# A change to a kernel

A Trainium2 kernel in raw Bass. Each change is traced through the code before it is run; then its result is given, and at the end why.

## The inputs

From the reference program:

~~~python
D_MODEL = 2048
BATCH = 1
SEQ = 512
DEPTH = 1
CTX_LEN = 256
GRID_W = 64
EPS = 1e-6
MIX_W = D_MODEL
HY_W = D_MODEL // 4
MLA_HEADS = 8
MLA_DN = 128
MLA_DR = 64
MLA_DV = 128
MLA_W = MLA_HEADS * MLA_DV
Q_RANK = D_MODEL // 4
KV_RANK = D_MODEL // 8
POOL_W = D_MODEL // 4
POOL_WINDOWS = (2, 4, 8, 16)
N_POOL_GROUPS = len(POOL_WINDOWS)
POOL_GROUP = POOL_W // N_POOL_GROUPS
SHORT_CONV = 3
FILTER_EMB = 33
FILTER_BANDS = (FILTER_EMB - 1) // 2
FILTER_HIDDEN = 64
DECAY_TARGET = 1e-2
FAST_DECAY = 0.3
SLOW_DECAY = 1.5
ROPE_BASE = 10000.0
Q_BLOCK = 128
ATTN_SCALE = (MLA_DN + MLA_DR) ** -0.5
OFF_HY = 0
OFF_HY_G = OFF_HY + 3 * HY_W
OFF_Q = OFF_HY_G + HY_W
OFF_KV = OFF_Q + Q_RANK
OFF_KR = OFF_KV + KV_RANK
OFF_MLA_G = OFF_KR + MLA_DR
OFF_POOL = OFF_MLA_G + MLA_W
OFF_POOL_G = OFF_POOL + POOL_W
N_IN = OFF_POOL_G + POOL_W
kernel_name = "hybrid_hyena_mla_pool_prefix_dit"
~~~

The reference program's inputs, by name, type and shape:

~~~text
x: float32 [1, 512, 2048]
c: float32 [1, 2048]
ctx: float32 [1, 256, 2048]
c_ctx: float32 [2048]
norm_g: float32 [1, 2048]
w_ada: float32 [1, 2048, 6144]
b_ada: float32 [1, 6144]
w_in: float32 [1, 2048, 4928]
hy_conv_w: float32 [1, 3, 1536]
hy_conv_b: float32 [1, 1536]
hf_w1: float32 [1, 33, 64]
hf_b1: float32 [1, 64]
hf_freq: float32 [1, 64]
hf_w2: float32 [1, 64, 64]
hf_b2: float32 [1, 64]
hf_w3: float32 [1, 64, 2048]
hy_bias: float32 [1, 2, 512]
q_norm_g: float32 [1, 512]
w_uq: float32 [1, 512, 1536]
kv_norm_g: float32 [1, 256]
w_ukv: float32 [1, 256, 2048]
w_pool: float32 [1, 4, 128, 128]
pool_scale: float32 [1, 512]
w_out: float32 [1, 2048, 2048]
final_norm_g: float32 [2048]
~~~

## The kernel

This version passes the check below. Parts that the changes do not touch are left out, as marked.

~~~python
import math
from contextlib import ExitStack
import numpy as np
import concourse.bass as bass
from concourse import mybir
F32 = mybir.dt.float32
F32R = mybir.dt.float32r
ALU = mybir.AluOpType
ACT = mybir.ActivationFunctionType
AX = mybir.AxisListType
P = 128
D = 2048
# ... lines 13 to 18 left out
SCALE = (DN + DR) ** -0.5
HF = L // 2
P_BSH, P_BSC, P_NG = 0, 16, 32
P_CW, P_CB, P_HB, P_QG, P_KG, P_PS = 48, 84, 96, 104, 108, 110
N_PAR = 114
T_POOL, T_Q = 13, 17
U_KV = 21 * L
U_COLS = U_KV + 3 * LK
A_TILES = 7
A_BANKS = (0, 1, 2, 3, 4, 6)
B_GROUPS = 16
CH = 4
KW = 3
TF, TC = (4, 20), (9, 25)
NEIGHBOURS = (2, 2, 8, 8, 10, 10, 18, 19, 26, 26, 30, 34)
# ... lines 34 to 42 stand in the diff
    (7, 0), (6, 0), (4, 0), (2, 0), (2, 1), (7, 1), (6, 1), (4, 1), (5, 0), (5, 1), (3, 0), (3, 1)) for c in range(2)]
BANKS = {1: (0, 2), 2: (0, 2), 7: (4, 0), 4: (4, 0), 6: (6, 2), 5: (6, 2), 3: (6, 2)}
SIDES = (1, 7, 6, 4, 2, 5, 3)
PLACE = {1: 0, 7: 1, 6: 2, 4: 3, 2: 0, 5: 0, 3: 3}
ENDS = ((2, 0), (3, 0), (0, 0), (1, 0), (0, 1), (1, 1), (2, 1), (3, 1), (2, 2), (3, 2), (2, 3), (3, 3), (0, 2), (1, 2), (0, 3), (1, 3))
LAST_TOKENS = (2, 3, 0, 1)
def chunk_of(u, b, c):
    return CHUNKS.index((u, b, c))
# ... lines 51 to 57 stand in the diff
PI_MAX = 3.1415925
def backbone(nc, mem, t, out):
    U, UG, at = mem["U"], mem["UG"], mem["at"]
    ident, ones, eps = mem["ident"], mem["ones"], mem["eps"]
    with ExitStack() as ctx:
        def alloc(name, cols, dt=F32):
            return ctx.enter_context(nc.sbuf_tensor(name, [P, cols], dt))
        def sem(name):
# ... lines 66 to 68 left out
        par, comb = first_in[:, 2 * KT + 131:2 * KT + 131 + N_PAR], first_in[:, 2 * KT + 131 + N_PAR:]
        mod, scale_bias = alloc("mod", 4 * KT), alloc("scale_bias", KT)
        nrm, small, shift_cols = alloc("nrm", 8), alloc("hy_small", 8), alloc("shift_cols", 10)
        psum = ctx.enter_context(nc.psum_tensor("pp", [P, 8, 512], F32))
        ps = [psum[:, i, :] for i in range(8)]
        AW = A_TILES * P
        FREE = 43.75
        h_hi, h_lo = at("h_hi", FREE, KT * L, F32R), at("h_lo", FREE + 16, KT * L, F32R)
        wb_hi = at("w_hi", FREE + 32, 2 * 1024, F32R)
        wb_raw, wb_lo = at("w_raw", FREE + 36, KW * 1024), at("w_lo", FREE + 36, KW * 1024, F32R)
        TAB, TMP = FREE + 42, FREE + 54
        c_in_place, tmp, rstd, rstd_c = at("c_raw", TAB, KT * LC), at("h_tmp", TAB + 8, 2 * LK), at("rstd", TAB + 11, L), at("rstd_c", TMP, LC)
# ... lines 81 to 87 stand in the diff
        c_hi, c_lo = at("hc_hi", 38.5, 2 * LC, F32R), at("hc_lo", FREE + 29, 2 * LC, F32R)
        wa_hi, wa_lo = at("wa_hi", 32, 2 * AW, F32R), at("wa_lo", 35.5, 2 * 6 * P, F32R)
        late_gates, gates_out = at("late_gates", 35, 2 * L), nc.dram_tensor("late_gates_out", [P, 2 * L], F32, kind="Internal").ap()
        fwd_hi, fwd_raw, fwd_lo = at("fwd_hi", TAB, 1536, F32R), at("fwd_raw", TAB + 4, 1536), at("fwd_lo", TAB + 4, 1536, F32R)
        inv_hi, inv_raw, inv_lo = at("inv_hi", TAB + 3, L, F32R), at("inv_raw", TAB + 7, L), at("inv_lo", TAB + 7, L, F32R)
        by_time = [at(f"y_by_time{x}", p, L) for x, p in enumerate((TAB + 8, TAB + 10))]
        last_hi, last_raw, last_lo = at("last_hi", 42.75, 256, F32R), at("last_raw", 43.25, 256), at("last_lo", 43.25, 256, F32R)
        T = at("temps", TMP, 5 * L)
# ... lines 96 to 98 left out
        steps_ = at("filter_steps", FREE, 4 * L)
# ... lines 100 to 107 left out
        head_raw, wh_lo_, wh_hi_ = at("wh_raw", FREE, 2560), at("wh_lo", FREE + 5, 2560, F32R), at("wh_hi", FREE + 16, 2560, F32R)
        q_hi, q_lo = at("q_hi", FREE + 10, 2 * L, F32R), at("q_lo", FREE + 12, 2 * L, F32R)
        qr = at("q_rope", FREE + 14, 2 * L, F32R)
        k_hi, k_lo = at("k_hi", FREE + 21, 2 * LK, F32R), at("k_lo", FREE + 24, 2 * LK, F32R)
        v_hi, v_lo = at("v_hi", FREE + 27, 6 * 256, F32R), at("v_lo", FREE + 30, 6 * 256, F32R)
        pt_hi, pt_lo = at("pt_hi", FREE + 33, 6 * L, F32R), at("pt_lo", TAB + 10, 6 * L, F32R)
# ... lines 114 to 117 left out
        side_places = ((33, 37), (TAB, TAB + 4), (FREE + 33, FREE + 37), (FREE + 25, FREE + 29))
        side_hi = [at(f"side_hi{i}", p[0], 2048, F32R) for i, p in enumerate(side_places)]
        side_lo = [at(f"side_lo{i}", p[1], 2048, F32R) for i, p in enumerate(side_places)]
        wo_places = (FREE, FREE + 5, FREE + 10, FREE + 21)
        wo_raw = [at(f"wo_raw{i}", p, 2048) for i, p in enumerate(wo_places)]
        wo_low_ = [at(f"wo_lo{i}", p, 2048, F32R) for i, p in enumerate(wo_places)]
        wo_high_ = [at("wo_hi0", 19, 2048, F32R), at("wo_hi1", FREE + 16, 2048, F32R), at("wo_hi2", 29, 2048, F32R)]
# ... lines 125 to 127 left out
        product7 = [[at(f"product7_{b}{t}", p, L) for t, p in enumerate(x)] for b, x in enumerate(((FREE + 14, FREE + 15), (FREE + 41, 42.5)))]
        part6 = [at(f"part6_{t}", p, L) for t, p in enumerate((FREE + 9, FREE + 20))]
# ... lines 130 to 144 left out
        def w_sum(u, b, c):
            return w_sums[4 * SUMS.index(u) + 2 * b + c, :, :]
# ... lines 147 to 150 left out
        def wa_raw(j):
            return (wa_first if j < EARLY else wa_raw_)[:, (j % 2) * AW:(j % 2 + 1) * AW]
# ... lines 153 to 202 left out
        k_swapped, q_swapped = U[:, 9 * L:10 * L], at("q_swapped", FREE + 39, L)
# ... lines 204 to 208 left out
        pool_hi = [at(f"pool_hi{g}", p, L, F32R) for g, p in enumerate((FREE + 39, 42.5, FREE + 40, FREE + 41))]
        pool_lo = [at(f"pool_lo{g}", 16 + T_POOL + g, L, F32R) for g in range(4)]
        wp_hi, wp_lo = at("w_pool_hi", FREE + 4, 4 * P, F32R), at("w_pool_lo", TMP + 4, 4 * P, F32R)
# ... lines 212 to 238 left out
        ada_mm, rows_done, comb_mm = sem("ada_mm"), sem("rows_done"), sem("comb_mm")
        mod_done, mod_scale, first_x_in, scaled = sem("mod_done"), sem("mod_scale"), sem("first_x_in"), sem("scaled")
# ... lines 241 to 245 left out
        tab_in, hf_in, feat_in = sem("tab_in"), sem("half_in"), sem("feat_in")
        kr_part, kr_added = sem("k_rope_part"), sem("k_rope_added")
# ... lines 248 to 282 left out
        mix_hi, mix_lo, gate_out = sem("mix_hi"), sem("mix_lo"), sem("gate_out")
        wo_hi, wo_lo, wo_mm = sem("wo_hi_done"), sem("wo_lo_done"), sem("wo_mm")
        res_done, osq_done, fin_done, stored = sem("y_done_o"), sem("sq_done_o"), sem("fin_done"), sem("stored")
        row_sum, row_scale, gained, fin_act = sem("row_sum"), sem("row_scale_done"), sem("gained"), sem("fin_act")
        def x_there(eng, k):
            if k == 0:
                eng.wait_ge(first_x_in, 16)
            else:
# ... lines 291 to 297 stand in the diff
        def chunk_done(eng, n):
            if n % 4 == 3:
                eng.wait_ge(tile_mm, 2 * (n // 4) + 2)
            else:
                eng.wait_ge(mmc_done, 3 * (n // 4) + n % 4 + 1)
        block = ctx.enter_context(nc.Block())
        @block.sync
        def _(eng):
# ... lines 306 to 315 left out
            def load_ada(b):
                if b >= 3:
                    eng.wait_ge(ada_mm, b - 2)
                dst, src = (ada[b % 3][:, 0:2048], t["w_scale"][b]) if b < EARLY else (ada[b % 3][:], t["w_ada"][b - EARLY])
                eng.dma_start(dst, src).then_inc(ada_in[b % 3], 16)
            def load_wa(j):
                if j >= 2:
                    eng.wait_ge(wa_lo_done, j - 1)
                if j >= EARLY + 2:
# ... lines 325 to 331 stand in the diff
            load_ada(1)
# ... lines 333 to 341 stand in the diff
                if j in X_STEPS:
                    load_x(X_STEPS.index(j))
            def swap_rows(dst, src):
                eng.dma_start(dst[0::2, :], src[1::2, :]).then_inc(swap_in, 16)
                eng.dma_start(dst[1::2, :], src[0::2, :]).then_inc(swap_in, 16)
            def swap_queries(p):
                eng.wait_ge(qr_copy, p + 1)
                if p:
# ... lines 350 to 359 left out
            eng.wait_ge(ada_mm, KT - 1)
# ... lines 361 to 369 left out
            for n in range(KW, 4 * B_GROUPS):
# ... lines 371 to 396 left out
                if 0 <= k < KT:
                    if k >= 2:
                        eng.wait_ge(row_sums, KT + k - 1)
                    elif k == 0:
# ... lines 401 to 438 left out
            def load_out(n):
# ... lines 440 to 442 left out
                if u in SUMS:
                    eng.wait_ge(sum_in[SUMS.index(u)], 128)
# ... lines 445 to 466 left out
            for i, tok in enumerate(LAST_TOKENS):
                left = y_left[:, 2 * tok * L:2 * (tok + 1) * L]
                rows = slice(tok * P, (tok + 1) * P)
                if i < 3:
                    for b in (2, 3):
                        eng.wait_ge(fin_done, 2 * i + b - 1)
                        eng.dma_start(out[rows, b * L:(b + 1) * L], y_block(tok, b)).then_inc(stored, 16)
                    eng.wait_ge(fin_act, 2 * i + 2)
                    eng.dma_start(out[rows, 0:1024], left).then_inc(stored, 16)
                else:
                    eng.wait_ge(fin_done, 7)
                    eng.dma_start(out[rows, 1024:1536], y_block(tok, 2)).then_inc(stored, 16)
                    eng.wait_ge(fin_act, 7)
                    eng.dma_start(out[rows, 0:L], left[:, 0:L]).then_inc(stored, 16)
                    eng.wait_ge(fin_done, 8)
                    eng.dma_start(out[rows, 1536:D], y_block(tok, 3)).then_inc(stored, 16)
            eng.wait_ge(stored, 208)
        @block.gpsimd
        def _(eng):
# ... lines 486 to 490 left out
            def sum_transfer(i):
# ... lines 492 to 495 left out
                elif u in (5, 7):
# ... lines 497 to 516 left out
            for o in range(2):
# ... lines 518 to 528 left out
                for i, slot in enumerate(SUM_SLOTS):
# ... lines 530 to 546 left out
            for g in range(4):
# ... lines 548 to 565 left out
                if g in SUM_POOLS:
                    sum_transfer(len(SUM_SLOTS) + SUM_POOLS.index(g))
            chunk_done(eng, 4 * B_GROUPS - 2)
            eng.wait_ge(sum_mm, 5)
            for g in (1, 2, 3, 0):
                if g == 0:
                    for i, n in enumerate(SUM_STEPS):
                        eng.wait_ge(s_mm, n)
                        sum_transfer(len(SUM_SLOTS) + len(SUM_POOLS) + i)
# ... lines 575 to 589 left out
            def gains(*blocks):
                for tok, b in blocks:
# ... lines 592 to 611 left out
            for u in (5, 3):
                for c in range(2):
                    side(u, c)
            eng.wait_ge(gain_in, 32 + 16)
            gains((2, 0), (3, 0), (0, 0), (1, 0), (0, 1), (1, 1))
            right(1, (2, 3))
            right(1, (0, 1))
            gains((2, 1), (3, 1), (2, 2), (3, 2), (2, 3), (3, 3), (0, 2), (1, 2))
# ... lines 620 to 625 stand in the diff
                x_there(eng, j)
                if j >= 2:
                    eng.wait_ge(mmA_done, j - 1)
                eng.wait_ge(mod_scale, j + 1)
                eng.activation(a_hi[:, s * L:(s + 1) * L], x_tile(j), ACT.Copy, scale=mod[:, 4 * j + 2:4 * j + 3]).then_inc(a_hi_done, 1)
                c_there(eng, j)
                eng.activation(lane(c_hi, s, LC, LC), c_tile(j), ACT.Copy, scale=mod[:, 4 * j + 3:4 * j + 4]).then_inc(a_hi_done, 1)
            def token_square(k):
# ... lines 634 to 643 left out
                eng.activation(tmp[:, s * LK + L:(s + 1) * LK], c_tile(k), ACT.Square).then_inc(csq, 1)
            def token_root(r):
                eng.wait_ge(sum_mm, 2)
                eng.activation(tmp[:, r * LC:(r + 1) * LC], ps[7][:, r * LC:(r + 1) * LC], ACT.Sqrt, bias=eps[:, 0:1], scale=1.0 / D).then_inc(root_done, 1)
            def tokens(k):
                if k >= KT - 3:
                    eng.wait_ge(mmA_done, KT + 2)
                eng.wait_ge(scaled, k + 1)
# ... lines 652 to 674 stand in the diff
                    eng.wait_ge(mmA_done, j - 1)
                eng.activation(lane(wa_hi, j % 2, AW - DR, AW), wa_raw(j)[:, 0:AW - DR], ACT.Copy).then_inc(wa_hi_done, 1)
            eng.wait_ge(cond_in, 16)
            eng.activation(silu_c[:], cond, ACT.Silu).then_inc(silu_done, 1)
            eng.wait_ge(silu_done, 1)
            eng.wait_ge(const, 3)
            eng.activation(spread[:].rearrange("p (k r) -> p k r", r=32)[:, :, 0:2],
                           silu_c[:].rearrange("p (k r) -> p k r", r=2), ACT.Copy).then_inc(silu_done, 1)
            def sine(layer):
# ... lines 684 to 703 stand in the diff
                    eng.activation(nrm[:, 0:1], eps[:, 0:1], ACT.Sqrt)
                if j == 0:
                    token_square(0)
                    token_square(1)
                    context_square(0)
                if j + 1 < KT - 1:
                    context_square(j + 1)
                if j + 2 == KT - 1:
# ... lines 712 to 715 left out
                if j + 1 in X_STEPS:
                    p = X_STEPS.index(j + 1)
# ... lines 718 to 733 left out
            def centre(i):
                eng.activation(conv_out(i), conv_raw(i), ACT.Identity, bias=par[:, P_CB + i:P_CB + i + 1],
                               scale=par[:, P_CW + 12 + i:P_CW + 13 + i]).then_inc(centre_done, 1)
# ... lines 737 to 739 left out
            def late_gates_done():
                eng.wait_ge(gates_back, 64 + 16)
                for i in range(2):
                    eng.activation(ug(14 + i), ug(14 + i), ACT.Silu, bias=shift_cols[:, 2 + i:3 + i], scale=1.0).then_inc(evA_done, 1)
# ... lines 744 to 747 left out
            def context_shift(i):
                eng.wait_ge(a_scaled, 5 + i)
                x = U[:, U_KV + i * LK:U_KV + (i + 1) * LK]
                eng.activation(x[:, 0:L], x[:, 0:L], ACT.Identity, bias=shift_cols[:, 4 + i:5 + i], scale=1.0)
                eng.activation(x[:, L:LK], x[:, L:LK], ACT.Identity, bias=shift_cols[:, 7 + i:8 + i], scale=1.0).then_inc(evA_done, 1)
            def evacuate(e):
                bank = ps[e % 2][:]
                eng.wait_ge(tile_mm, e + 1)
                if e < 6 or 10 <= e < 14:
# ... lines 757 to 760 left out
                    elif 4 <= i < 8:
                        eng.wait_ge(conv_done, i - 3)
                    elif e == 13:
                        eng.wait_ge(conv_done, 9)
                    elif e == 12:
# ... lines 766 to 773 left out
                elif e < 18:
                    eng.wait_ge(f_mm, 8)
                elif e < 22:
# ... lines 777 to 781 left out
            def last_centre():
                eng.wait_ge(conv_done, 11)
                eng.wait_ge(ev_done, 14)
                eng.activation(conv_out(11), conv_raw(11), ACT.Identity, bias=par[:, P_CB + 11:P_CB + 12],
                               scale=par[:, P_CW + 23:P_CW + 24]).then_inc(centre_done, 1)
# ... lines 787 to 821 left out
            def biased(n):
                o = n // 2
                eng.wait_ge(tr_done, 2 * n + 2)
                for c in (2 * (n % 2), 2 * (n % 2) + 1):
                    eng.activation(u(c), u(c), ACT.Copy, scale=par[:, P_HB + 4 * o + c:P_HB + 4 * o + c + 1]).then_inc(bias_done, 1)
# ... lines 827 to 841 left out
            def context_root():
                eng.wait_ge(sum_mm, 4)
                eng.activation(prob(1)[:, 0:L], ps[4][:], ACT.Sqrt, bias=eps[:, 0:1], scale=1.0 / 256)
                eng.activation(prob(1)[:, L:LK], ps[5][:, 0:LC], ACT.Sqrt, bias=eps[:, 0:1], scale=1.0 / 256).then_inc(root_done, 1)
# ... lines 846 to 851 left out
            def query_root():
                eng.wait_ge(sum_mm, 5)
                eng.activation(tb, ps[4][:], ACT.Sqrt, bias=eps[:, 0:1], scale=1.0 / 512).then_inc(root_done, 1)
            def context_high():
                eng.wait_ge(comb_mm, KT + 2)
# ... lines 857 to 901 left out
            def exp(n):
# ... lines 903 to 906 left out
                eng.activation(prob(n % 3).rearrange("p (a b) -> p a b", a=2), psum[:, 2 * (n % 2):2 * (n % 2) + 2, 0:384], ACT.Exp,
                               bias=st[:, 4 * s + 1:4 * s + 2], scale=SCALE, accum_out=st[:, 4 * s + 2:4 * s + 3]).then_inc(e_done, 1)
# ... lines 909 to 916 left out
            def side_high(u, c):
                n = 2 * SIDES.index(u) + c
# ... lines 919 to 921 left out
                elif n == 1:
                    eng.wait_ge(pool_out, 4)
                elif u == 7:
                    eng.wait_ge(side_made, 1 + c)
                elif u == 6:
                    eng.wait_ge(side_made, 3 + c)
                    eng.wait_ge(pv_mm, 8)
                elif u == 4:
                    eng.wait_ge(o_done, 8)
                elif u == 2:
                    eng.wait_ge(wo_mm, 4)
                elif u == 5:
# ... lines 934 to 939 left out
            def wo_high(n):
# ... lines 941 to 943 left out
                elif n == 0:
                    eng.wait_ge(qr_lo, 8)
                elif n == 2:
                    eng.wait_ge(pool_mm, 4)
                eng.activation(wo_high_[n % N_HIGH][:], wo_raw[n % N_RAW][:], ACT.Copy).then_inc(wo_hi, 1)
            def hold(u, b):
                eng.wait_ge(wo_mm, chunk_of(u, b, 1) + 1)
                for i, x in enumerate((product1 if u == 1 else product7)[b]):
                    eng.activation(x[:], ps[BANKS[u][b] + i][:], ACT.Copy, scale=-1.0).then_inc(held, 1)
# ... lines 953 to 958 left out
            def last_root(i):
                tok = LAST_TOKENS[i]
                eng.wait_ge(osq_done, ended(tok, 3))
                eng.wait_ge(row_sum, 1 + i)
                eng.activation(rs[:, 3 * tok + 1:3 * tok + 2], ss[:, 4 * tok + 3:4 * tok + 4], ACT.Sqrt, bias=rs[:, 3 * tok:3 * tok + 1],
                               scale=1.0 / D).then_inc(root_done, 1)
            def last_scale(i):
                tok = LAST_TOKENS[i]
                eng.wait_ge(row_scale, i + 1)
                eng.wait_ge(gained, 14 if i >= 2 else 12)
                for b in range(2):
                    eng.activation(y_block(tok, b), y_block(tok, b), ACT.Copy, scale=rs[:, 3 * tok + 2:3 * tok + 3]).then_inc(fin_act, 1)
# ... lines 971 to 976 left out
            for i in range(2):
                eng.wait_ge(a_scaled, i + 1)
                eng.activation(conv_raw(i), ps[i][:], ACT.Identity, bias=shift_cols[:, i:i + 1], scale=1.0).then_inc(evA_done, 1)
            for n in range(4 * B_GROUPS):
# ... lines 981 to 984 left out
                if n == 0:
                    eng.activation(tmp[:, L:LK], ps[7][:, 0:256], ACT.Sqrt, bias=eps[:, 0:1], scale=1.0 / D).then_inc(root_done, 1)
# ... lines 987 to 1037 left out
                for o in range(2):
# ... lines 1039 to 1043 left out
                    if f == 5:
                        eng.wait_ge(norm_mm, o + 1)
                        eng.activation(small[:, 0:4], ps[7][:, 0:4], ACT.Sqrt, bias=eps[:, 0:1], scale=0.5).then_inc(norm_root, 1)
# ... lines 1047 to 1061 left out
                for o in range(2):
                    if n - TC[o] in INVERSE:
                        inverse_by_time(2 * o + INVERSE.index(n - TC[o]))
# ... lines 1065 to 1135 left out
            for n in range(10, 28):
# ... lines 1137 to 1152 left out
                    side_high(3, 0)
                    row_squares(2, 1)
                    row_squares(3, 1)
                if n == 23:
                    side_high(3, 1)
                if n == 24:
                    row_squares(2, 2)
                    row_squares(3, 2)
# ... lines 1161 to 1174 stand in the diff
            eng.wait_ge(fin_act, 8)
            eng.dma_start(out[P:2 * P, L:1024], y_block(1, 1)).then_inc(stored, 16)
        @block.vector
        def _(eng):
            steps = [0]
            def link(ins):
                steps[0] += 1
                ins.then_inc(step, 1)
# ... lines 1183 to 1185 left out
            eng.memset(spread[:], 0.0).then_inc(const, 1)
            eng.wait_ge(cond_in, 16)
            eng.scalar_tensor_tensor(out=scale_bias[:], in0=par[:, P_BSC:P_BSC + KT], scalar=1.0, in1=par[:, P_NG:P_NG + KT],
                                     op0=ALU.add, op1=ALU.mult).then_inc(const, 1)
            def first_tokens(j):
                s = j % 2
                m = mod[:, 4 * j:4 * j + 4]
# ... lines 1193 to 1195 left out
            def first_context(j):
                s = j % 2
                m = mod[:, 4 * j:4 * j + 4]
# ... lines 1199 to 1201 left out
            def shifted(j):
                w = wa_raw(j)
                eng.wait_ge(wa_in[j % 2], 16 * (j // 2) + 16)
                eng.wait_ge(mod_done, shifts_of(j))
                if j == EARLY:
                    eng.memset(shift_x[:, AW - DR:AW], 0.0)
                    eng.memset(shift_c[:, 3 * P - DR:3 * P], 0.0)
                for dst, x, sh in ((shift_x[:, 0:AW - DR], w[:, 0:AW - DR], mod[:, 4 * j:4 * j + 1]),
                                   (shift_c[:, 0:3 * P - DR], w[:, 4 * P:AW - DR], mod[:, 4 * j + 1:4 * j + 2])):
                    if j == EARLY:
                        ins = eng.tensor_scalar(dst, x, sh, None, ALU.mult)
                    else:
                        eng.wait_ge(row_sums, shifts_of(j) - 1)
                        ins = eng.scalar_tensor_tensor(out=dst, in0=x, scalar=sh, in1=dst, op0=ALU.mult, op1=ALU.add)
                ins.then_inc(row_sums, 1)
# ... lines 1217 to 1235 left out
            def scale(k):
# ... lines 1237 to 1239 left out
                eng.scalar_tensor_tensor(out=tmp[:, s * LK:s * LK + L], in0=x_tile(k), scalar=mod[:, 4 * k + 2:4 * k + 3],
                                         in1=rstd[:], op0=ALU.mult, op1=ALU.mult).then_inc(scaled, 1)
            def tokens(k):
# ... lines 1243 to 1245 left out
                eng.scalar_tensor_tensor(out=h_lo[:, bass.ts(k, L)], in0=tmp[:, s * LK:s * LK + L], scalar=mod[:, 4 * k:4 * k + 1],
# ... lines 1247 to 1253 left out
            def context_normed(i):
                eng.wait_ge(*((evA_done, 5 + i) if i < 2 else (kr_added, 2 * KT)))
# ... lines 1256 to 1258 left out
            def key_part_added(j, part):
                n = LC if part else L
                dst, x = k_rope[:, part * L:part * L + n], ps[7][:, 0:n]
                eng.wait_ge(kr_part, 2 * j + part + 1)
                if j == 0:
                    eng.tensor_copy(dst, x).then_inc(kr_added, 1)
                else:
                    eng.wait_ge(kr_added, 2 * j + part - 1)
                    eng.tensor_tensor(dst, x, dst, ALU.add).then_inc(kr_added, 1)
            def hidden(layer):
                a = arg
                eng.wait_ge(mlp_mm, layer + 1)
                bias = hf[0:64, 128:129] if layer == 0 else hf[0:64, 130:131]
                eng.tensor_scalar(a, ps[6][0:64, :], bias, hf[0:64, 129:130], ALU.add, ALU.mult).then_inc(mlp_arg, 1)
# ... lines 1273 to 1275 left out
                link(eng.tensor_scalar(r, a, 1.0 / (2 * math.pi), MAGIC, ALU.mult, ALU.add))
                link(eng.tensor_scalar(r, r, MAGIC, None, ALU.subtract))
                for part in TWO_PI:
                    link(eng.scalar_tensor_tensor(out=a, in0=r, scalar=-part, in1=a, op0=ALU.mult, op1=ALU.add))
                eng.tensor_scalar(a, a, -PI_MAX, PI_MAX, ALU.max, ALU.min).then_inc(mlp_arg, 1)
            hidden(0)
            reduced(0)
            first_tokens(0)
# ... lines 1284 to 1292 stand in the diff
                    first_context(j + 1)
                    key_part_added(j, 1)
# ... lines 1295 to 1303 stand in the diff
                    shifted(j + 1)
                if j == 0:
                    square_sum(0)
                    square_sum(1)
                    first_context_sum(0)
                if j + 1 < KT - 1:
                    first_context_sum(j + 1)
                if j + 2 == KT - 1:
                    first_context_sum(KT - 1)
                if j + 1 in X_STEPS:
                    p = X_STEPS.index(j + 1)
                    square_sum(2 * p)
                    square_sum(2 * p + 1)
                if j + 2 == KT:
                    key_part_added(KT - 1, 0)
                if j >= 12:
                    tokens(2 * j - 24)
                if j + 2 == KT:
                    key_part_added(KT - 1, 1)
                if j >= 12:
                    tokens(2 * j - 23)
                if j >= 11:
                    scale(2 * j - 22)
                    scale(2 * j - 21)
# ... lines 1328 to 1340 left out
            def gate_rows_done():
                eng.wait_ge(comb_mm, KT + 2)
# ... lines 1343 to 1347 left out
            def neighbour_taps(i):
                src, dst = conv_raw(i), conv_out(i)
                eng.wait_ge(centre_done, i + 1)
                link(eng.scalar_tensor_tensor(out=dst[:, 1:L], in0=src[:, 0:L - 1], scalar=par[:, P_CW + i:P_CW + i + 1],
                                              in1=dst[:, 1:L], op0=ALU.mult, op1=ALU.add))
                eng.scalar_tensor_tensor(out=dst[:, 0:L - 1], in0=src[:, 1:L], scalar=par[:, P_CW + 24 + i:P_CW + 25 + i],
# ... lines 1354 to 1478 left out
            def context_norm(i):
                x = kv_t(i)
                eng.scalar_tensor_tensor(out=x, in0=x, scalar=par[:, P_KG + i:P_KG + i + 1], in1=r_kv,
# ... lines 1482 to 1499 left out
            def query_norm():
                for i in range(4):
                    x = q_t(i)
                    eng.scalar_tensor_tensor(out=x, in0=x, scalar=par[:, P_QG + i:P_QG + i + 1], in1=tb,
# ... lines 1504 to 1586 left out
            def pooled(g):
# ... lines 1588 to 1591 left out
                eng.scalar_tensor_tensor(out=x, in0=ps[7][:], scalar=par[:, P_PS + g:P_PS + g + 1], in1=x,
                                         op0=ALU.mult, op1=ALU.mult).then_inc(pool_out, 1)
            def side_low(u, c):
                n = 2 * SIDES.index(u) + c
# ... lines 1596 to 1615 left out
            def block_out(tok, b):
                half = b % 2
                u = (3 if tok < 2 else 5) if b >= 2 else (2 if tok < 2 else 4)
                n = chunk_of(u, half, 1)
                eng.wait_ge(wo_mm, n + (n < 27 or tok == 1))
                bank, g, y = ps[BANKS[u][half] + tok % 2][:], gate_rows_[:, b * L:(b + 1) * L], y_block(tok, b)
                dst = bank
                if u == 4:
                    eng.wait_ge(held6, 2 * half + 2)
                    link(eng.tensor_tensor(bank, bank, part6[tok % 2][:], ALU.subtract))
                if b >= 2:
                    eng.wait_ge(x_added[0 if b == 2 else 1 if tok >= 2 else 2], 64 if b == 2 else 32)
                if u == 5:
                    dst = part6[tok % 2][:]
                link(eng.tensor_tensor(dst, bank, g, ALU.mult))
                eng.tensor_tensor(y, dst, y, ALU.add).then_inc(res_done, 1)
            def row_mean(i):
                tok = LAST_TOKENS[i]
                r = rs[:, 3 * tok:3 * tok + 1]
                eng.wait_ge(osq_done, ended(tok, 2))
                link(eng.tensor_reduce(r, ss[:, 4 * tok:4 * tok + 3], AX.X, ALU.add))
                eng.tensor_scalar(r, r, 1.0 / D, EPS, ALU.mult, ALU.add).then_inc(row_sum, 1)
            def last_blocks(i):
                tok = LAST_TOKENS[i]
                r = rs[:, 3 * tok:3 * tok + 3]
                eng.wait_ge(root_done, i + 7)
                eng.reciprocal(r[:, 2:3], r[:, 1:2]).then_inc(row_scale, 1)
                eng.wait_ge(row_scale, i + 1)
                eng.wait_ge(gained, 14 if i >= 2 else 12)
                mid, end = y_block(tok, 2), y_block(tok, 3)
                eng.tensor_scalar(mid, mid, r[:, 2:3], None, ALU.mult).then_inc(fin_done, 1)
                if i >= 2:
                    eng.scalar_tensor_tensor(out=as2(end), in0=as2(end), scalar=r[:, 2:3], in1=gain[:, 6:8, :], op0=ALU.mult, op1=ALU.mult).then_inc(fin_done, 1)
                else:
                    eng.tensor_scalar(end, end, r[:, 2:3], None, ALU.mult).then_inc(fin_done, 1)
# ... lines 1651 to 1655 left out
            scale(8)
            scale(9)
            for n in range(4 * B_GROUPS):
# ... lines 1659 to 1670 left out
                if n == 0:
                    tokens(8)
                    tokens(9)
                    scale(10)
                    scale(11)
                    tokens(10)
                    tokens(11)
                    scale(12)
                    scale(13)
                if n == 1:
                    tokens(12)
                    tokens(13)
                    scale(14)
                    scale(15)
# ... lines 1685 to 1868 left out
            for n in range(10, 28):
                if n == 12:
                    block_out(2, 0)
                    block_out(3, 0)
                if n == 14:
                    block_out(0, 0)
                    block_out(1, 0)
                if n == 16:
                    block_out(0, 1)
                    block_out(1, 1)
                if n == 20:
                    without_first(1)
                if n == 22:
                    block_out(2, 1)
                    block_out(3, 1)
                if n == 24:
                    block_out(2, 2)
                    block_out(3, 2)
# ... lines 1887 to 1904 stand in the diff
        @block.tensor
        def _(eng):
            def at_work(n):
# ... lines 1908 to 1933 stand in the diff
                ch, cl = lane(c_hi, s, LC, LC), lane(c_lo, s, LC, LC)
                a, b = lane(wa_hi, s, AW, AW)[:, i * P:(i + 1) * P], lane(wa_lo, s, 6 * P, 6 * P)[:, i * P:(i + 1) * P]
                xs = ((a, hh), (b, hh), (a, hl)) if first else ((a, hh), (a, hl), (b, hh))
                for n, (w, x) in enumerate(xs):
# ... lines 1938 to 1944 stand in the diff
                    for n, (w, x) in enumerate(((a, ch), (a, cl), (b, ch))):
                        mm = eng.matmul(ps[5][:, (i - 4) * LC:(i - 3) * LC], w, x, start=first and n == 0 and i == 4, stop=last and n == 2,
                                        skip_group_check=True)
                return mm
            def key_part_of(j, part):
                s = j % 2
                if part:
                    eng.wait_ge(a_lo_done, 2 * j + 2)
                    eng.wait_ge(kr_added, 2 * j + 1)
# ... lines 1954 to 1961 left out
            def shift_columns():
                eng.wait_ge(row_sums, KT)
                eng.wait_ge(csum_done, KT)
                eng.wait_ge(kr_added, 2 * KT)
# ... lines 1966 to 1972 left out
                    eng.wait_ge(feat_in, 16)
                    eng.matmul(ps[6][0:64, :], hf[0:33, 0:64], feats, start=True, stop=True).then_inc(mlp_mm, 1)
                else:
                    eng.wait_ge(mlp_sin, 1)
                    eng.matmul(ps[6][0:64, :], hf[0:64, 64:128], sines[0], start=True, stop=True).then_inc(mlp_mm, 1)
            eng.wait_ge(const, 1)
            at_work(4)
            hidden(0)
# ... lines 1981 to 1987 stand in the diff
                    eng.wait_ge(wa_lo_done, j + 1)
                    eng.wait_ge(a_lo_done, 2 * j + 1)
                else:
                    eng.wait_ge(wa_hi_done, 1)
                    eng.wait_ge(a_hi_done, 1)
                if j == 1:
                    eng.wait_ge(ident_in, 16)
                if j == KT - 1:
                    eng.wait_ge(kr_added, 2 * j)
                    key_part_of(j, 0)
                for i in range(6):
                    if j == 0 and i == 5:
                        eng.wait_ge(mlp_arg, 3)
                    mm = tile(i, j)
                    if j == KT - 1:
                        if i < 2:
                            mm.then_inc(mmA_done, 1)
                        if i == 1:
                            key_part_of(j, 1)
# ... lines 2007 to 2033 stand in the diff
                kk = (n % CH) * CH + k
                hh, hl = h_hi[:, kk * L:(kk + 1) * L], h_lo[:, kk * L:(kk + 1) * L]
                o, ol = (n % 2) * 1024 + k * 256 + i * P, (n % KW) * 1024 + k * 256 + i * P
                a, b = wb_hi[:, o:o + P], wb_lo[:, ol:ol + P]
                for m, (w, x) in enumerate(((a, hh), (a, hl), (b, hh))):
                    mm = eng.matmul(ps[i][:], w, x, start=(kk == 0 and m == 0), stop=(kk == KT - 1 and m == 2))
                return mm
            def half_chunk(n, part):
# ... lines 2042 to 2105 left out
            def gate_sums():
# ... lines 2107 to 2111 left out
                mm.then_inc(comb_mm, 1)
# ... lines 2113 to 2175 left out
            for n in range(4 * B_GROUPS):
                half_chunk(n, 0)
                for o in range(2):
# ... lines 2179 to 2193 left out
                    if n - TC[o] in UNTURNED:
                        unturned(2 * o + UNTURNED.index(n - TC[o]))
# ... lines 2196 to 2212 left out
            def both(hi, lo, a, n, rows=slice(None)):
                return hi[rows, a:a + n], lo[rows, a:a + n]
# ... lines 2215 to 2224 left out
            def keys(h, part):
# ... lines 2226 to 2229 left out
                elif part == 0 and h % 2:
                    eng.wait_ge(o_done, h - 2)
                elif part == 0 and h:
                    eng.wait_ge(v_lo_done, 3 * p)
                elif h:
# ... lines 2235 to 2240 left out
            def value_tiles(p, b):
# ... lines 2242 to 2244 left out
                elif b == 1 and p:
                    eng.wait_ge(o_done, 2 * p)
                elif b == 2:
# ... lines 2248 to 2288 left out
            def values(h):
                p, hh = h // 2, h % 2
                eng.wait_ge(pt_lo_done, 4 * h + 4)
                eng.wait_ge(v_lo_done, 3 * p + 3)
                if h == 7:
                    eng.wait_ge(o_done, 7)
                elif h < 6 and hh:
                    eng.wait_ge(k_lo_done, 4 * p + 7)
                elif h < 6:
                    eng.wait_ge(qr_copy, p + 2)
                for k in range(6):
                    mm = passes(ps[6][:], both(v_hi, v_lo, k * 256 + hh * P, P), both(pt_hi, pt_lo, k * L, L), k == 0, k == 5)
                mm.then_inc(pv_mm, 1)
# ... lines 2302 to 2308 left out
            def out_part(n, tok):
                u, b, c = CHUNKS[n]
                eng.wait_ge(wo_lo, n + 1)
                eng.wait_ge(mix_lo, 2 * SIDES.index(u) + c + 1)
# ... lines 2313 to 2319 left out
            def out_chunk(n):
                u, b, c = CHUNKS[n]
                if c == 0:
                    if n == 4:
                        eng.wait_ge(pt_lo_done, 32)
                    elif n == 6:
                        eng.wait_ge(o_done, 8)
                        eng.wait_ge(pool_out, 4)
                    elif u == 4:
                        eng.wait_ge(held, 2 * b + 6)
                    elif u == 2:
                        eng.wait_ge(held, 2 * b + 2)
                    elif u in (7, 6):
                        eng.wait_ge(res_done, ended(1, u == 6))
                    elif u == 5:
                        eng.wait_ge(held6, 2 * b + 2)
                    elif u == 3:
# ... lines 2337 to 2344 left out
            for n in range(34):
# ... lines 2346 to 2348 left out
                if i == 2 and p:
                    values(2 * p - 1)
                if i == 6:
                    values(2 * p)
# ... lines 2353 to 2389 left out
            values(7)
# ... lines 2391 to 2403 left out
        def at(name, tile, cols, dt=F32):
            return nc.alloc_sbuf_tensor_at(name, [P, cols], dt, offset=base + int(tile * 2048))
        mem["at"], mem["UG"], mem["U"] = at, alloc("UG", KT * L), alloc("U", U_COLS)
        backbone(nc, mem, t, out)
def layout(inputs):
# ... lines 2409 to 2412 left out
    par = np.concatenate([
# ... lines 2414 to 2429 left out
    blocks = np.concatenate([ss[:, :, EARLY:LATE], late, ss[:, :, LATE:]], axis=2)
# ... lines 2431 to 2435 left out
    rows = [m[mirror if i % 2 else fours] for i, m in enumerate(waves)]
    tables = np.concatenate([m[i * P:(i + 1) * P, 0:256 if odd else P] for odd, m in zip((0, 1, 0, 1), rows) for i in range(2)]
# ... lines 2438 to 2459 left out
        at = np.concatenate([np.arange(8), np.arange(L - 8, L)])
# ... lines 2461 to 2468 left out
    return {
# ... lines 2470 to 2480 left out
        "first": np.concatenate([np.stack([cols(f["c"], KT), cols(f["c_ctx"], KT)], axis=2).reshape(P, 2 * KT), hf, par,
# ... lines 2482 to 2484 left out
        "w_scale": np.ascontiguousarray(ss[:, :, :EARLY, 1].transpose(2, 1, 0, 3)).reshape(EARLY, P, 2048),
        "w_ada": np.ascontiguousarray(blocks.transpose(2, 1, 0, 3, 4)).reshape(KT - EARLY + 1, P, 4096),
# ... lines 2487 to 2501 left out
~~~

## The check

Each version is built for the chip and then run in the instruction-level simulator with its race detector on. The run must end, and the outputs must be finite and agree with the reference within bounds. A version can fail by a data race, a semaphore race, a deadlock, NaN or inf, wrong values, a read of memory that it has not written, or a refusal by the build. The simulator fills memory that was never written with NaN and refuses most reads of bytes that still belong to an earlier tile.

## Change 1, to the kernel above

~~~diff
--- before.py
+++ after.py
@@ -34,9 +34,10 @@
 GATES = 39
 INVERSE, UNTURNED = (6, 9), (7, 10)
 X_STEPS = (0, 2, 4, 5, 7, 8, 9, 10)
-EARLY, LATE = 2, 13
+EARLY, LATE = 2, 10
 def block_of(k):
     return k + (k >= LATE)
+STRIPS = {-1: (0,), 0: (1,), 1: (2, 3), 3: (4, 5), 5: (6, 7), 7: (8, 9), 9: (LATE, 11), 10: (12, 13), 12: (14, 15), 14: (16,)}
 def shifts_of(k):
     return (k + 1 if k >= LATE else LATE - 1 + k if k < EARLY else k - 1)
 CHUNKS = [(1, 0, 0), (1, 1, 0), (1, 0, 1), (1, 1, 1)] + [(u, b, c) for u, b in (
@@ -51,7 +52,7 @@
 def ended(tok, b):
     return ENDS.index((tok, b)) + 1
 SUMS = (5, 7, 6, 4)
-SUM_SLOTS, SUM_POOLS, SUM_STEPS = (8, 10, 12, 14, 16, 18, 24, 26, 28, 30, 32, 34, 36), (0, 2), (1, 2, 4, 5, 7, 8, 10, 11, 13, 14, 16, 17, 19, 20, 22, 23, 25)
+SUM_SLOTS, SUM_POOLS, SUM_STEPS = (8, 10, 12, 14, 16, 18, 24, 26, 28, 30, 32, 34, 36), (), (1, 2, 4, 5, 7, 8, 10, 11, 13, 14, 16, 17, 19, 20, 21, 22, 23, 25, 26)
 N_RAW, N_HIGH = 4, 3
 MAGIC = 1.5 * 2.0 ** 23
 TWO_PI = (6.28125, 0.0019340515136719, 1.2556659e-06)
@@ -81,7 +82,7 @@
         a_hi, a_lo = at("a_hi", FREE + 14, 2 * L, F32R), at("a_lo", FREE + 30, 2 * L, F32R)
         spread = at("silu_spread", FREE + 13, 32 * KT)
         shift_x, shift_c = at("shift_x", TMP + 0.5, AW), at("shift_c", TMP + 2.25, 3 * P)
-        rows = at("mod_rows", 39.5, 256)
+        rows = at("mod_rows", FREE + 28, 512)
         ada = [at(f"ada_raw{s}", p, 4096) for s, p in enumerate((16, 24, FREE + 32))]
         wa_raw_ = at("wa_raw", FREE + 6, 2 * AW)
         wa_first = at("wa_first", FREE + 22, EARLY * AW)
@@ -291,7 +292,10 @@
                 eng.wait_ge(x_in[k // 2 % 4], 16 * (k // 8) + 16)
         def c_there(eng, k):
             eng.wait_ge(c_in[k // 2 % 2], 16 * (k // 4) + 16)
-        def modulated(eng, k):
+        def comb_column(b):
+            return 4 * (b in (x[-1] for x in STRIPS.values() if len(x) == 2))
+        def modulated(eng, b):
+            k = max(b - (b >= LATE), 0)
             eng.wait_ge(mod_scale, k + 1)
             if k >= EARLY:
                 eng.wait_ge(mod_done, k + 1 if k >= LATE else k - EARLY + 1)
@@ -325,7 +329,6 @@
                     eng.wait_ge(row_sums, shifts_of(j - 2))
                 eng.dma_start(wa_raw(j)[:, 0:AW - DR], t["wa"][j, :, :]).then_inc(wa_in[j % 2], 16)
             eng.dma_start(ada[0][:, 0:1024], t["w_scale"][0, :, 0:1024]).then_inc(ada_in[0], 16)
-            eng.dma_start(ada[0][:, 1024:2048], t["w_scale"][0, :, 1024:2048]).then_inc(hf_in, 16)
             load_wa(0)
             eng.dma_start(UG[:, 0:L], t["xT"][:, 0:L]).then_inc(first_x_in, 16)
             load_c(0)
@@ -333,9 +336,8 @@
             load_x(0)
             load_wa(1)
             for j in range(2, KT):
-                if j == LATE:
-                    load_ada(LATE)
-                load_ada(block_of(j))
+                for b in STRIPS.get(j - 1, ()):
+                    load_ada(b)
                 if j % 2 == 0:
                     load_c(j // 2)
                 load_wa(j)
@@ -620,6 +622,7 @@
         @block.scalar
         def _(eng):
             eng.dma_start(feats, t["feats"]).then_inc(feat_in, 16)
+            eng.dma_start(ada[0][:, 1024:2048], t["w_scale"][0, :, 1024:2048]).then_inc(hf_in, 16)
             eng.dma_start(mem["ident"][:], t["ident"]).then_inc(ident_in, 16)
             def first_tokens(j):
                 s = j % 2
@@ -652,23 +655,26 @@
                 s = k % 2
                 eng.activation(h_hi[:, bass.ts(k, L)], tmp[:, s * LK:s * LK + L], ACT.Identity,
                                bias=mod[:, 4 * k:4 * k + 1], scale=1.0).then_inc(h_hi_done, 1)
-            def rows_out(b):
-                eng.wait_ge(ada_mm, b + 1)
-                a = P if b < EARLY else 0
-                eng.activation(rows[:, a:256], ps[7][:, a:256], ACT.Copy).then_inc(rows_done, 1)
+            def rows_out(j):
+                blocks = STRIPS[j]
+                eng.wait_ge(ada_mm, blocks[-1] + 1)
+                a = P if blocks[0] < EARLY else 0
+                eng.activation(rows[:, a:256 * len(blocks)], ps[7][:, a:256 * len(blocks)], ACT.Copy).then_inc(rows_done, 1)
             def shift_of(k, at_column):
                 eng.activation(mod[:, 4 * k:4 * k + 2], ps[7][:, at_column:at_column + 2], ACT.Identity,
                                bias=par[:, P_BSH + k:P_BSH + k + 1], scale=1.0).then_inc(mod_done, 1)
-            def modulation(j):
-                eng.wait_ge(comb_mm, block_of(j) + 1)
-                eng.activation(mod[:, 4 * j + 2:4 * j + 4], ps[7][:, 2:4], ACT.Identity, bias=scale_bias[:, j:j + 1],
-                               scale=par[:, P_NG + j:P_NG + j + 1]).then_inc(mod_scale, 1)
-                if j >= EARLY:
-                    shift_of(j, 0)
-            def late_shifts():
-                eng.wait_ge(comb_mm, LATE + 1)
-                for k in range(EARLY):
-                    shift_of(k, 2 * k)
+            def modulation(b):
+                eng.wait_ge(comb_mm, b + 1)
+                a = comb_column(b)
+                if b == LATE:
+                    for k in range(EARLY):
+                        shift_of(k, a + 2 * k)
+                    return
+                k = b - (b > LATE)
+                eng.activation(mod[:, 4 * k + 2:4 * k + 4], ps[7][:, a + 2:a + 4], ACT.Identity, bias=scale_bias[:, k:k + 1],
+                               scale=par[:, P_NG + k:P_NG + k + 1]).then_inc(mod_scale, 1)
+                if k >= EARLY:
+                    shift_of(k, a)
             def rows_of_w(j):
                 eng.wait_ge(wa_in[j % 2], 16 * (j // 2) + 16)
                 if j >= 2:
@@ -684,20 +690,19 @@
                 eng.wait_ge(mlp_arg, 2 * layer + 2)
                 eng.activation(sines[layer], arg, ACT.Sin).then_inc(mlp_sin, 1)
             eng.activation(nrm[:, 0:1], eps[:, 0:1], ACT.Sin)
-            rows_out(0)
+            rows_out(-1)
             rows_of_w(0)
             eng.wait_ge(const, 4)
             modulation(0)
             first_tokens(0)
             sine(0)
             for j in range(KT - 1):
-                if j + 1 == LATE:
-                    rows_out(LATE)
-                    late_shifts()
-                rows_out(block_of(j + 1))
+                if j in STRIPS:
+                    rows_out(j)
                 if j == 0:
                     rows_of_w(1)
-                modulation(j + 1)
+                for b in STRIPS.get(j, ()):
+                    modulation(b)
                 first_tokens(j + 1)
                 if j == 1:
                     sine(1)
@@ -1161,14 +1166,15 @@
                 if n == 26:
                     for tok in range(2, 4):
                         row_squares(tok, 3)
+                    last_root(0)
+                    last_root(1)
+            last_scale(0)
             row_squares(0, 2)
             row_squares(1, 2)
-            last_root(0)
-            last_root(1)
+            last_scale(1)
             row_squares(0, 3)
             last_root(2)
-            for i in range(3):
-                last_scale(i)
+            last_scale(2)
             row_squares(1, 3)
             last_root(3)
             last_scale(3)
@@ -1284,9 +1290,6 @@
             first_context(0)
             hidden(1)
             for j in range(KT - 1):
-                if j + 1 == LATE:
-                    for k in range(EARLY):
-                        shifted(k)
                 first_tokens(j + 1)
                 if j != 11:
                     key_part_added(j, 0)
@@ -1295,9 +1298,12 @@
                 else:
                     first_context(j + 1)
                     key_part_added(j, 0)
+                    key_part_added(j, 1)
                     token_reciprocal(0)
                     token_reciprocal(1)
-                    key_part_added(j, 1)
+                if j + 1 == LATE:
+                    for k in range(EARLY):
+                        shifted(k)
                 if j == 0:
                     reduced(1)
                 if j + 1 >= EARLY:
@@ -1887,18 +1893,19 @@
                 if n == 26:
                     block_out(2, 3)
                     block_out(3, 3)
+                    row_mean(0)
+                    row_mean(1)
                 wo_low(n)
                 if n in (16, 17):
                     side_low(5, n - 16)
                 if n in (22, 23):
                     side_low(3, n - 22)
-            block_out(0, 2)
-            block_out(1, 2)
-            for i in range(3):
-                row_mean(i)
+            for i in range(2):
+                block_out(i, 2)
+                last_blocks(i)
+            row_mean(2)
             block_out(0, 3)
-            for i in range(3):
-                last_blocks(i)
+            last_blocks(2)
             row_mean(3)
             block_out(1, 3)
             last_blocks(3)
@@ -1908,26 +1915,24 @@
                 for _ in range(n):
                     eng.matmul(ps[5][:, 0:P], ones[:], ones[:], start=True, stop=True)
             def ada_vectors(b):
-                if b:
-                    eng.wait_ge(mod_scale, b - (b > LATE))
-                if b > EARLY:
-                    eng.wait_ge(mod_done, b - EARLY + (EARLY - 1) * (b > LATE))
                 eng.wait_ge(ada_in[b % 3], 16 * (b // 3) + 16)
-                n = P if b < EARLY else 256
+                n, a = P if b < EARLY else 256, 256 + 64 * comb_column(b)
                 for kk in range(KT):
                     if b == 0 and kk == 8:
                         at_work(1)
                         eng.wait_ge(hf_in, 16)
                     strip = kk % 4
-                    mm = eng.matmul(ps[7][32 * strip:32 * strip + 32, 256 - n:256], spread[:, 32 * kk:32 * kk + 32],
+                    mm = eng.matmul(ps[7][32 * strip:32 * strip + 32, a - n:a], spread[:, 32 * kk:32 * kk + 32],
                                     ada[b % 3][:, kk * n:(kk + 1) * n], start=kk < 4, stop=kk >= KT - 4,
                                     tile_position=(0, 32 * strip))
                 mm.then_inc(ada_mm, 1)
-            def combine(b):
-                eng.wait_ge(rows_done, b + 1)
-                if b >= EARLY:
-                    eng.matmul(ps[7][:, 0:2], rows[:, 0:P], comb[:], start=True, stop=True)
-                eng.matmul(ps[7][:, 2:4], rows[:, P:2 * P], comb[:], start=True, stop=True).then_inc(comb_mm, 1)
+            def combine(j):
+                eng.wait_ge(rows_done, sorted(STRIPS).index(j) + 1)
+                for b in STRIPS[j]:
+                    c, r = comb_column(b), 64 * comb_column(b)
+                    if b >= EARLY:
+                        eng.matmul(ps[7][:, c:c + 2], rows[:, r:r + P], comb[:], start=True, stop=True)
+                    eng.matmul(ps[7][:, c + 2:c + 4], rows[:, r + P:r + 2 * P], comb[:], start=True, stop=True).then_inc(comb_mm, 1)
             def tile(i, j):
                 first, last, s = j == 0, j == KT - 1, j % 2
                 hh, hl = a_hi[:, s * L:(s + 1) * L], a_lo[:, s * L:(s + 1) * L]
@@ -1938,7 +1943,7 @@
                     if first and i == 0 and n:
                         eng.wait_ge(*((a_lo_done, 1) if n == 2 else (wa_lo_done, 1)))
                     mm = eng.matmul(ps[A_BANKS[i]][:], w, x, start=first and n == 0, stop=last and n == 2)
-                if i == 5 and j in (11, 12):
+                if i == 5 and j == 11:
                     key_part_of(j, 1)
                 if i >= 4:
                     eng.wait_ge(a_lo_done, 2 * j + 2)
@@ -1981,7 +1986,7 @@
             eng.wait_ge(silu_done, 2)
             ada_vectors(0)
             at_work(2)
-            combine(0)
+            combine(-1)
             at_work(4)
             for j in range(KT):
                 if j:
@@ -2007,27 +2012,29 @@
                         if i == 2:
                             shift_columns()
                         continue
-                    if i == 0:
+                    if i == 0 and j in STRIPS:
                         if j:
                             eng.wait_ge(kr_added, 2 * j)
-                        ada_vectors(LATE if j + 1 == LATE else block_of(j + 1))
-                    if i == 1:
-                        combine(LATE if j + 1 == LATE else block_of(j + 1))
+                        else:
+                            eng.wait_ge(mod_scale, 1)
+                        for b in STRIPS[j]:
+                            ada_vectors(b)
+                    if i == 1 and j in STRIPS:
+                        combine(j)
                         if j == 0:
                             hidden(1)
-                    if j + 1 == LATE and i == 2:
-                        ada_vectors(block_of(LATE))
-                    if j + 1 == LATE and i == 3:
-                        combine(block_of(LATE))
                     if i == 3 and j == 11:
-                        modulated(eng, j + 1)
+                        eng.wait_ge(kr_added, 2 * j)
                         square_sums()
-                    if i == 4 - (j not in (11, 12)):
-                        modulated(eng, j + 1)
-                        if j == 11:
+                    if i == 3 + (j == 11):
+                        if j in STRIPS:
+                            modulated(eng, STRIPS[j][-1])
+                        elif j == 11:
                             eng.wait_ge(root_done, 2)
+                        else:
+                            eng.wait_ge(kr_added, 2 * j)
                         key_part_of(j, 0)
-                    if i == 4 and j not in (11, 12):
+                    if i == 4 and j != 11:
                         key_part_of(j, 1)
                 mm.then_inc(mmA_done, 1)
             def products(n, k, i):
~~~

### Trace

1. Hunks in order.
 - Constants: `LATE` goes from 13 to 10. `STRIPS` groups ada blocks per step. `SUM_POOLS` and `SUM_STEPS` are changed.
 - `rows` moves from tile 39.5 (256 columns) to `FREE + 28` (512 columns).
 - `comb_column` is new, and `modulated` is now keyed by block (`mod_scale`, `mod_done`).
 - Sync: the second half of `ada[0]` moves to the scalar queue (`hf_in`), and `load_ada` follows `STRIPS`.
 - Scalar: `rows_out` and `modulation` work per strip (bank 7, `rows`, `mod`). The tail reorders roots, scales and squares.
 - Vector: `shifted(0)`, `shifted(1)` and `key_part_added(11, 1)` move, and the tail is reordered.
 - Tensor: `ada_vectors`, `combine`, key parts and waits on bank 7.

2. Block coverage. The strips give step -1: 0; 0: 1; 1: 2,3; 3: 4,5; 5: 6,7; 7: 8,9; 9: 10,11; 10: 12,13; 12: 14,15; 14: 16. With `k = b - (b > LATE)`, step 9 gives k=10, step 10 gives k=11,12, step 12 gives k=13,14 and step 14 gives k=15. Each `first_tokens(j + 1)` therefore has its scale by step j. Block 10 returns before `mod_scale`, so k=10 is increment 11, matching `mod_scale, k + 1`.

3. `mod_done` counts. k=2..9 give 1..8, block 10 gives 9 and 10, and k=10 gives 11. `shifts_of` returns k-1, then 9 and 10, then k+1. Vector runs `shifted(9)` at j=8, then at j=9 `shifted(0)`, `shifted(1)` and `shifted(10)`. The `row_sums` waits 7, 8, 9, 10 are met in that order.

4. Could the loads deadlock? `load_ada(b)` waits for `ada_mm` of b-2.
 - At sync j=4, block 5 waits for 3, which block 2 gives at tensor step 1. Blocks 2 and 3 were loaded at sync j=2, where block 3 needs only `ada_mm` 1.
 - At sync j=11, block 13 waits for 11, given at step 9 from blocks 10 and 11 loaded at j=10.
 - At sync j=15, block 16 waits for 14, given at step 10.
 - Slots are b%3, and the wait covers b-3. No cycle appears.
 - `load_wa(12)` waits for `row_sums` 11, reached by vector at j=9.

5. Does `rows` at `FREE + 28` collide? It takes FREE+28 to FREE+29. `c_lo` starts at FREE+29, and `wa_first` ends at FREE+25.5. It lies in `h_lo` tile 12, which `tokens(12)` writes in main-loop n=1. The last read is `combine(14)`. Vector's `shifted(15)` waits for `mod_done` 16, which scalar gives only after `comb_mm` 17, so that write is ordered behind the read. Buffers in the left-out allocation lines cannot be checked.

6. Contents of `rows`. A second block of a pair has `comb_column` 4, so `a = 256 + 256 = 512` and it writes bank 7 columns 256:512. `rows_out` copies 0:512 and `combine` reads from r=256. Early blocks write and read 128:256. The second block's `start` clears bits over the bank but not data, and the first block's group is already complete. Values close. `rows_done` wants sorted index + 1, 1 to 10, and one increment comes per strip.

7. Bank 7 between strips and key parts. `ada_vectors` at j>=1 follows `eng.wait_ge(kr_added, 2 * j)`. `key_part_of(j, 0)` follows `modulated(eng, STRIPS[j][-1])`. For block 11 that is `mod_scale` 11 and `mod_done` 11. At j=11, `kr_added` 22 precedes `square_sums()`, and `root_done` 2 precedes the key part. Vector then takes parts 0 and 1 in order. These close.

8. Bank 7 inside a strip. For `STRIPS[1] = (2, 3)`, `combine(1)` issues:
 - block 2 into columns 0:2;
 - block 2 into 2:4 with `.then_inc(comb_mm, 1)`, giving 3;
 - at once, with no wait, block 3 into 4:6;
 - block 3 into 6:8, giving 4.

 Scalar runs `modulation(2)`: `eng.wait_ge(comb_mm, b + 1)` is a wait for 3, then it reads `ps[7][:, 2:4]` and, in `shift_of`, `ps[7][:, 0:2]`. Is anything between those reads and the tensor writes for block 3? The tensor's next wait on `mod_scale` is `modulated` at i==3, after both writes. Nothing orders the two.

9. Do disjoint columns save it? The bytes differ: 0:4 read against 4:8 written. The Trainium skill's PSUM page says that a TensorE write and a ScalarE read of one bank and quadrant collide at disjoint columns too, and that guarding must be by bank and quadrant. Both accesses span all four quadrants of bank 7.

10. Was this excluded before? The old `combine(b)` put its only increment on its last matmul, and the next `ada_vectors` waited for `mod_scale` and `mod_done`. The old `ada_vectors(1)` wrote 128:256 and still waited for `mod_scale` 1 while scalar read 2:4; the new code keeps that wait at j=0. `token_root` also waits for `sum_mm` 2 before reading either half of bank 7. The new pairs break that separation, seven times: at steps 1, 3, 5, 7, 9, 10 and 12. At step 9 scalar has four reads for block 10 (two shifts of two columns each) that may meet block 11's writes. Whether the detector counts unordered same-bank accesses or only overlap in time is not settled by the code.

11. The `hf_in` transfer. The second half of `ada[0]` still raises `hf_in` by 16, and tensor waits for it at kk==8. It has no earlier user. Closed.

12. Sum transfers. 13 + 0 + 19 = 32, the same as 13 + 2 + 17. The largest `s_mm` wait is 26. The body of `sum_transfer` is left out.

13. Tail counts.
 - At n=26, vector `row_mean(0)` needs `osq_done` 9, given by scalar at n=24.
 - Scalar `last_root(0)` needs `osq_done` 11 and `row_sum` 1, and gives `root_done` 7.
 - Vector then runs `block_out(0, 2)` and `last_blocks(0)`, which gives `row_scale` 1 and frees `last_scale(0)`.
 - Scalar squares (0,2) and (1,2) give `osq_done` 13 and 14. Vector `row_mean(2)` needs 13.
 - `last_blocks(2)` needs `gained` 14, `root_done` 9 and so `osq_done` 15, given by the square after `block_out(0, 3)`.
 - `last_blocks(1)` needs `root_done` 8, already given. No cycle.

14. Weighing. Counts, values and loads close. The fault met first is in step 1's pair: scalar reads bank 7 for block 2 while tensor may write bank 7 for block 3. Because both matmuls are very short, a detector that demands overlap in time might miss it. One that works from ordering per bank reports it. The forecast is a PSUM bank conflict, with a pass as the alternative.

Verdict before the run: it fails with a data race (chance of passing: 40 in 100).

### Result

The version failed with a data race.

~~~text
PsumBankConflict: PSUM bank conflict (core 0): Activation READ(pp) and the earlier PE WRITE(pp) both use PSUM bank 7, partitions 0-31, and nothing orders them: the earlier instruction is PE instruction #117 and engine Activation is only synchronized with PE instructions through #115.
Prior Instruction I-4471 :  PE Matmult out=[dt.float32@pp_set+3590:[[4096, 128], [1, 2]]] in=[dt.float32@first_in_set+277:[[279, 128], [1, 2]], dt.float32@mod_rows_63_set+384:[[512, 128], [1, 128]]] start_tensor_calc=True stop_tensor_calc=True tile_size=(128, 128) tile_position=(0, 0)  update:S[comb_mm]++1
Current Instruction I-1048 : ACT Activation wait:S[comb_mm]>=3 out=[dt.float32@mod_set+10:[[64, 128], [1, 2]]] in=[dt.float32@pp_set+3586:[[4096, 128], [1, 2]], dt.float32@scale_bias_set+2:[[16, 128], [1, 1]], dt.float32@first_in_set+197:[[279, 128], [1, 1]], 0] func=ActivationFunctionType.Identity  update:S[mod_scale]++1
~~~

## Trying a fix

Step 8 found this. In the message, PE #117 writes bank 7 columns 6:8 for block 3, while ACT, satisfied by `comb_mm>=3` through #115, reads columns 2:4 for block 2. `modulation` must wait for its strip's last block, which mends all seven pairs.

~~~diff
--- before.py
+++ after.py
@@ -665,5 +665,5 @@
                                bias=par[:, P_BSH + k:P_BSH + k + 1], scale=1.0).then_inc(mod_done, 1)
             def modulation(b):
-                eng.wait_ge(comb_mm, b + 1)
+                eng.wait_ge(comb_mm, max(x[-1] for x in STRIPS.values() if b in x) + 1)
                 a = comb_column(b)
                 if b == LATE:
~~~

Every read in `modulation` now follows its strip's last write by `combine`. The next bank 7 writes stay behind `modulated` of the last block, or behind `mod_scale` 1 at step 0. `combine` issues both blocks without needing ACT between them, so no cycle arises, and no count or space changes. The remaining risk is a fault hidden until now, in the moved `rows`, the sum transfers or the reordered tail, where some lines are left out. Chance of passing: 77 in 100.

The patched version passed the check.

The run shows that the kernel, left-out lines included, now ends with finite, agreeing outputs and no reported race; the patched version was not run on a chip. The patch cures the fault, because each ACT read in `modulation` waits for its strip's last `combine` matmul. The first block's modulation can no longer overlap the second block's `combine` matmuls, and in one bank that overlap was the fault itself. The moved `rows` and the reordered tail were not tested alone.

## Why change 1 failed

The deciding rule is in the Trainium skill's PSUM page: a TensorE write and a ScalarE read must not share a bank and quadrant at once, even at disjoint columns.

Before the change, `combine` raised `comb_mm` only on its last matmul, and the next write to bank 7 waited for the block's reads: through `modulated` before the square sums or the key part, or through the waits at the head of `ada_vectors`. The change issued two blocks' matmuls in one `combine` with an increment after each block, so those waits no longer stood between a block's read and the next block's write.

Overlap on a chip would raise `PSUM_COLLISION` and could return wrong `mod` values.

The trace in hindsight. The forecast was right. Steps 8 and 9 decided it: the first found the unordered pair, and the second supplied the bank rule.

Step 10 has one false count: "scalar has four reads for block 10". `for k in range(EARLY)` with `EARLY` 2 gives two reads of two columns each. The seven pairs it lists recount correctly.

The result settles the doubt in steps 10 and 14 about overlap in time: the message objects because "nothing orders them".

Step 5 leaves other buffers open, and step 12 rests on a left-out `sum_transfer` body. Step 13 takes `osq_done` and `gained` increments partly from left-out bodies. The patched version shows no failure there in the simulator.

To carry over. When several groups of matmuls are batched into one PSUM bank with one increment each, check that a ScalarE or VectorE reader released by an earlier increment is ordered against the later matmuls into that bank and quadrant, even at other columns. Where the change drops the producer's wait for the reader, look there first.
